# Hybrid transformer layer: latent attention, state-space scan, gated feed-forward and norms

A Trainium2 kernel in Tile, and a series of changes to it. Each change is traced through the code, then its result is given.

The kernel holds activations as channel tiles over 576 tokens and splits most fp32 operands into a high and a low part, so that a product is three matmuls summed in PSUM. The step strings `ORDER_CONV`, `ORDER_SSD`, `ORDER_ATT` and `ORDER_FFN` interleave projections, convolution, chunked scan, attention and output products. The feed-forward forms its products from seven block products per tile and accumulates the down projection partly in DRAM. Slots of tagged pools such as `tpool`, `wpool` and `cpool` rotate, and semaphores generated from tile accesses order the engines. `ISSUE` fixes issue order on the engines that it names, and the last section, which ends with the final norm and the output, runs under `manual_schedule`.

## The inputs

The reference program's inputs, by name, type and shape:

~~~text
x_prompt: float32 [1, 512, 1024]
x_sample: float32 [1, 64, 1024]
cache_mla_ckv: float32 [1, 1, 256, 128]
cache_mla_krope: float32 [1, 1, 256, 32]
state_ssm: float32 [1, 1, 8, 64, 128]
state_conv: float32 [1, 1, 3, 1024]
w_in: float32 [1, 1024, 1960]
w_uq: float32 [1, 256, 768]
w_uk: float32 [1, 128, 8, 64]
w_uv: float32 [1, 128, 8, 64]
w_out: float32 [1, 1024, 1024]
norm_mix: float32 [1, 1024]
q_norm: float32 [1, 256]
kv_norm: float32 [1, 128]
ssd_norm: float32 [1, 512]
conv_w: float32 [1, 4, 1024]
conv_b: float32 [1, 1024]
dt_bias: float32 [1, 8]
a_log: float32 [1, 8]
d_skip: float32 [1, 8]
norm_ffn: float32 [1, 1024]
w_gate: float32 [1, 1024, 2816]
w_up: float32 [1, 1024, 2816]
w_down: float32 [1, 2816, 1024]
norm_final: float32 [1024]
~~~

## The kernel

This version passes the check below. Parts that the changes do not touch are left out, as marked.

~~~python
from contextlib import ExitStack
import numpy as np
import concourse.bacc as bacc
import concourse.bass as bass
import concourse.tile as tile
from concourse import mybir
from concourse.bass_utils import run_bass_kernel_spmd
from concourse._compat import with_exitstack
F32 = mybir.dt.float32
F32R = mybir.dt.float32r
AF = mybir.ActivationFunctionType
ALU = mybir.AluOpType
AX = mybir.AxisListType.X
PSUM = bass.MemoryType.PSUM
DRAM = bass.MemoryType.DRAM
P = 128
D = 1024
KT = D // P
TP, TS = 512, 64
T = TP + TS
TH = T // 2
PAST = 256
NKEY = T + PAST
H = 8
LQ, LKV = 256, 128
NOPE, ROPE, HD = 64, 32, 64
DFF = 2816
FT = DFF // P
FH = FT // 2
EPS = 1e-6
SCALE = (NOPE + ROPE) ** -0.5
UPW = 3 + TP + 3 + TS
LAST = 18
C_NM, C_NF, C_NL, C_QN, C_KN, C_SN = 0, 8, 16, 24, 26, 27
C_CW, C_CB, C_DS, C_DB, C_AL, C_N = 31, 63, 71, 75, 83, 91
WT_XBC, WT_Z = 0, 8
SM_M = 48
ORDER_CONV = "c3 c6 D c0 c2 U K R c4 c1 c5 c7 Q"
ORDER_SSD = "z0 a4 e4 b4 a0 z2 z1 s4 e0 a1 e1 z3 b0 P g4 s0 a2 g0 b1 s1 v0 v1 e2 a3 e3 g1 p0 b2 q00 k00 k01 q01 p1 k11 s2 b3 s3 g3 g2 k10 q10"
ORDER_ATT = "q11 N S03 y0 y1 y2 S01 S02 S00 S04 S13 y3 T00 X t0 S12 S11 T02 T01 F0 S14 p2 q20 V0 k20 k21 q21 S23 S10 W0 p3 T11 S24 S22 q30 F2 T12 T10 S21 k30 q31 k31 F3 S20 t1 V1 W1 S33 S32 T20 S30 t2 T21 T22 S34 V2 W2 T32 S31 F4 F5 F7 T31 T30 t3 F6 W3 V3"
ORDER_FFN = "O0 O1 Q0 G0 O2 x0 O3 Q1 Q3 O5 x1 Q2 O4 Q4 O6 x2 O7 Q5 x3 Q7 Q6"
@with_exitstack
def hybrid_layer_kernel(ctx: ExitStack, tc: tile.TileContext, a, o):
    nc = tc.nc
    pe, act, dve, pool, sp = nc.tensor, nc.scalar, nc.vector, nc.gpsimd, nc.sync
    def open_pool(name, **kw):
        p = tc.tile_pool(name=name, reuse_waits="tile", **kw)
        return p, p.__enter__()
    def close(p):
        p.__exit__(None, None, None)
    cst = ctx.enter_context(tc.tile_pool(name="cst", bufs=1))
    tpool = ctx.enter_context(tc.tile_pool(name="tpool", bufs=7))
    wpool = ctx.enter_context(tc.tile_pool(name="wpool", bufs=7))
    midp = ctx.enter_context(tc.tile_pool(name="midp", bufs=1))
    cpool = ctx.enter_context(tc.tile_pool(name="cpool", bufs=5))
    a_, apool = open_pool("apool", bufs=4)
    y_, ypool = open_pool("ypool", bufs=4, side="right")
    dpool = ctx.enter_context(tc.tile_pool(name="dpool", bufs=1, space=DRAM))
    psA_, psA = open_pool("psA", bufs=2, space=PSUM)
    def slot(pl, tag, name, **kw):
        return pl.tile([P, 2, T], F32, tag=tag, name=name, **kw)
    def tmp(name, w=T):
        return tpool.tile([P, UPW], F32, tag="t", name=name)[:, :w]
    def halves(ap):
        return ap.rearrange("p (a b) -> p a b", a=2)
    par = cst.tile([P, C_N], F32, name="par")
    act.dma_start(par, a["par"])
    act.preload_act_table_set("natural_log_exp_and_others")
    ident = cst.tile([P, P], F32, name="ident")
    ones = cst.tile([P, P], F32, name="ones")
    pool.memset(ones, 1.0)
    epsb = midp.tile([P, 48], F32, name="epsb")[:, :1]
    pool.memset(epsb, EPS)
    nepsb = cst.tile([P, 56], F32, name="nepsb")[:, :1]
    pool.memset(nepsb, -0.5 * EPS)
    def col(c):
        return par[:, c : c + 1]
    wout = [wpool]
    def wslot(wp, name, dt=F32):
        return wp.tile([P, 1024], dt, tag="w", name=name)
    def split_weights(raw, name, wp=None):
        n = raw.shape[1]
        hi, lo = (wslot(wp or wout[0], f"{z}_{name}", F32R)[:, :n] for z in ("wh", "wl"))
        act.copy(hi, raw)
        dve.tensor_tensor(lo, raw, hi.bitcast(F32), ALU.subtract)
        return hi, lo
    def weights(src, n, name):
        raw = wslot(wpool, f"wr_{name}")
        sp.dma_start(raw[:, :n], src)
        return split_weights(raw[:, :n], name)
    UNEVEN = (slice(0, 256), slice(256, T))
    def product(ps, terms, cuts, start=True, stop=True, m=P):
        last = len(terms) - 1
        for k, ((whi, wlo), (xhi, xlo)) in enumerate(terms):
            for i, (w, x) in enumerate(((whi, xhi), (whi, xlo), (wlo, xhi))):
                for hf, cols in enumerate(cuts):
                    pe.matmul(
                        ps[:m, hf, : cols.stop - cols.start], w, x[:, cols],
                        start=start and k == 0 and i == 0, stop=stop and k == last and i == 2,
                    )
    def wk(w, k, m=P):
        return tuple(z[:, k * m : (k + 1) * m] for z in w)
    def hilo(s):
        r = s.bitcast(F32R)
        return r[:, 0], r[:, 1]
    def split_scaled(s, src, g):
        act.activation(s.bitcast(F32R)[:, 0], src, AF.Copy if g is None else AF.Identity, scale=1.0 if g is None else g)
        if g is None:
            dve.tensor_tensor(s.bitcast(F32R)[:, 1], src, s[:, 0], ALU.subtract)
        else:
            dve.scalar_tensor_tensor(s.bitcast(F32R)[:, 1], src, g, s[:, 0], ALU.mult, ALU.subtract)
    def sum_squares(ssq, src, first):
        if first:
            act.activation(ssq, src, AF.Square)
        else:
            q = tmp("sq", src.shape[1])
            act.activation(q, src, AF.Square)
            dve.tensor_tensor(ssq, ssq, q, ALU.add)
    def mm_tile(name):
        return psA.tile([P, 2, 512], F32, tag="mm", name=name)
    def channel_sums(ssq, ps):
        for hf in range(2):
            pe.matmul(ps[:, hf, :TH], ones, ssq[:, hf * TH : (hf + 1) * TH], start=True, stop=True)
        return ps
    def norm_steps(R, src, n, view=lambda z: z, eps=True, y0=None):
        w = R.shape[1] if len(R.shape) == 2 else T
        y0, nv, u = (y0 if y0 is not None and z == "y" else view(tmp(f"nr_{z}", w)) for z in "yvu")
        def first():
            act.activation(y0, src, AF.Ln, scale=1.0 / n, bias=epsb if eps else 0.0)
            dve.tensor_scalar(nv, src, -0.5 / n, -0.5 * EPS if eps else 0.0, ALU.mult, ALU.add)
            act.activation(y0, y0, AF.Exp, scale=-0.5)
            act.activation(u, y0, AF.Square)
        def second():
            dve.tensor_tensor(u, u, nv, ALU.mult)
            dve.scalar_tensor_tensor(R, u, 1.5, y0, ALU.add, ALU.mult)
        return first, second, nv
    def norm_half(R, src, n, view=lambda z: z):
        first, second, nv = norm_steps(R, src, n, view)
        first()
        second()
        return nv
    def norm_factor(R, ps, n):
        norm_half(halves(R), ps[:, :, :TH], n, halves)
    HC = [slice(hf * TH, (hf + 1) * TH) for hf in range(2)]
    NF = 3
    psS_, psS = open_pool("psS", bufs=1, space=PSUM)
    st_, st = open_pool("st", bufs=3, side="right")
    xs = []
    ssq = tmp("ssq_x")
    R1 = cst.tile([P, T], F32, name="R1")
    R1h = halves(R1)
    pss = [psS.tile([P, 2, 512], F32, name=f"ps_first{i}") for i in range(2)] + [mm_tile("ps_first2")]
    warm = mm_tile("ps_warm")
    for i in range(8):
        pe.matmul(warm[:, 0, :P], ones, ones, start=True, stop=True)
    xsd, bc, sz = (midp.tile([P, 4, T], F32, tag=z, name=z) for z in ("xsd", "bc", "sz"))
    xrs = []
    for k in range(KT):
        xr = (xsd, bc)[k // 4][:, k % 4]
        xrs.append(xr)
        sp.dma_start(xr, a["xT"][:, k])
        wr = st.tile([P, NF * P], F32, tag="raw", name=f"wr_first{k}", bufs=KT)
        wh = st.tile([P, NF * P], F32R, tag="hi", name=f"wh_first{k}")
        wl = st.tile([P, NF * P], F32R, tag="lo", name=f"wl_first{k}")
        sp.dma_start(wr, a["w_first"][:, k])
        s = slot(ypool if k < 4 else apool, "a1" if k < 4 else "a2", f"xs{k}")
        xs.append(hilo(s))
        split_scaled(s, xr, col(C_NM + k))
        (dve.tensor_copy if k == 0 else act.copy)(wh, wr)
        dve.tensor_tensor(wl, wr, wh.bitcast(F32), ALU.subtract)
        sum_squares(ssq, xr, k == 0)
        if k == KT - 1:
            with tc.high_priority(60):
                norm_factor(R1, channel_sums(ssq, mm_tile("ps_norm")), D)
        for i in range(NF):
            product(pss[i], [(wk((wh, wl), i), xs[k])], HC, start=k == 0, stop=k == KT - 1)
    close(st_)
    ck_, ckp = open_pool("ckp", bufs=1, side="right")
    ckv = ckp.tile([P, 2, NKEY], F32R, name="ckv")
    krall = ckp.tile([ROPE, NKEY], F32, name="krall")
    qk_, qkp = open_pool("qkp", bufs=1, side="right")
    qk_bufs = [
        (qkp.tile([100, 2, T], F32, name=f"qs{i}"), qkp.tile([100, 2, NKEY], F32, name=f"ks{i}")) for i in range(2)
    ]
    for z, n, v, k0 in ((0, T, -1e30, 0), (1, NKEY, 1.0, 64)):
        m = qk_bufs[0][z][96:100]
        pool.memset(m, v)
        for sign in (1, -1):
            pool.affine_select(
                out=m, in_=m, pattern=[[0, 2], [sign, n]], compare_op=ALU.is_ge, fill=0.0,
                base=-k0 if sign > 0 else k0 + 63, channel_multiplier=-128 * sign,
# ... lines 192 to 209 left out
    def small_ps(tag, name):
        return psb.tile([P, 512], F32, tag=tag, name=name)
    def norm_ps():
        return psb.tile([P, 2, 512], F32, tag="nm", name="ps_norm", bufs=1)
    def steps(order, **do):
        for z in order.split():
            do[z[0]](*(int(i) for i in z[1:]))
    def down_half(ps, terms, cols, first=True, last=True):
        for k, ((whi, wlo), (xhi, xlo)) in enumerate(terms):
            for i, (w, x) in enumerate(((whi, xhi), (whi, xlo), (wlo, xhi))):
                pe.matmul(
                    ps, w, x[:, cols], start=first and k == 0 and i == 0, stop=last and k == len(terms) - 1 and i == 2,
                )
    def in_tile(t, m=P):
        w = weights(a["w_in"][t][:, : KT * m], KT * m, f"in{t}")
        ps = mm_tile(f"ps_in{t}")
        for hf, cols in enumerate(UNEVEN):
            down_half(ps[:, hf, : cols.stop - cols.start], [(wk(w, k, m), xs[k]) for k in range(KT)], cols)
        return ps[:m]
    k1, k2, kr1, kr2, kt, qt0, qt1 = (
        rotp.tile([P, T], F32, name=z) for z in ("k1", "k2", "kr1", "kr2", "kt", "qt0", "qt1")
    )
    wsm = rotp.tile([P, KT, SM_M], F32, name="w_small")
# ... lines 233 to 263 left out
    upper = apool.tile([P, P], F32, name="upper", bufs=1)
    sp.dma_start(upper, a["upper"])
    NCH = 5
    NC8 = NCH * H
    g1 = lambda name, w=NC8: ckp.tile([P, w], F32, name=name)
# ... lines 269 to 271 left out
    cumT = ckp.tile([NC8, P], F32, name="cumT")
    cumD = dpool.tile([NC8, P], F32, name="cumD")
    def step_sizes():
# ... lines 275 to 288 left out
        dve.tensor_tensor(qq, s1, s1, ALU.mult)
        dve.tensor_scalar(acc, qq, 1.0 / 15, None, ALU.mult)
        for d in (13, 11, 9, 7, 5, 3):
            dve.scalar_tensor_tensor(acc, acc, 1.0 / d, qq, ALU.add, ALU.mult)
        dve.scalar_tensor_tensor(acc, acc, 1.0, s1, ALU.add, ALU.mult)
        dve.tensor_scalar(dt, dt, 0.0, None, ALU.max)
        dve.scalar_tensor_tensor(dt, acc, 2.0, dt, ALU.mult, ALU.add)
        pool.memset(dt[TS:, 4 * H :], 0.0)
        act.activation(ea, par[:, C_AL : C_AL + H], AF.Exp)
        dve.scalar_tensor_tensor(ch(dA), ch(dt), -1.0, ea.unsqueeze(1).to_broadcast([P, NCH, H]), ALU.mult, ALU.mult)
    def step_sums():
        pcum = small_ps("sc", "ps_cum")
        pe.matmul(pcum[:, :NC8], upper, dA, start=True, stop=True)
        dve.tensor_copy(cum, pcum[:, :NC8])
        dve.tensor_scalar(ncum, pcum[:, :NC8], -1.0, None, ALU.mult)
    def step_rows():
        pct = small_ps("sc", "ps_cumT")
        pe.transpose(pct[:NC8, :P], cum, ident)
        dve.tensor_copy(cumT, pct[:NC8, :P])
        pool.dma_start(cumD, cumT)
    hcw = apool.tile([P, 40], F32, name="hcw", bufs=1)
    dve.tensor_scalar(hcw, par[:, C_CW : C_CW + 40], 0.5, None, ALU.mult)
    hist = ypool.tile([P, 8, 3], F32, name="hist", bufs=1)
    sp.dma_start(hist, a["state_convT"])
    nconv = apool.tile([P, 8, 6], F32, name="nconv", bufs=1)
    def conv_tile(t):
        ps = in_tile(WT_XBC + t)
        up = tmp(f"up{t}", UPW)
        pool.memset(up[:, 0:3], 0.0)
        act.copy(up[:, 3 + TP : 6 + TP], hist[:, t])
        n0 = UNEVEN[1].start
        dve.tensor_tensor(up[:, 3 : 3 + n0], ps[:, 0, :n0], R1[:, :n0], ALU.mult)
        dve.tensor_tensor(up[:, 3 + n0 : 3 + TP], ps[:, 1, : TP - n0], R1[:, n0:TP], ALU.mult)
        dve.tensor_tensor(up[:, 6 + TP :], ps[:, 1, TP - n0 : T - n0], R1[:, TP:], ALU.mult)
        pool.tensor_copy(nconv[:, t, 0:3], up[:, TP : TP + 3])
        pool.tensor_copy(nconv[:, t, 3:6], up[:, UPW - 3 :])
        n = UPW - 3
        acc = tmp(f"cacc{t}", n)
        act.activation(acc, up[:, 0:n], AF.Identity, scale=hcw[:, 4 * t : 4 * t + 1], bias=hcw[:, 32 + t : 33 + t])
        for j in range(1, 4):
            dve.scalar_tensor_tensor(acc, up[:, j : j + n], hcw[:, 4 * t + j : 4 * t + j + 1], acc, ALU.mult, ALU.add)
        if t == 3:
            tc.keep_in_program_order(act.preload_act_table_set("exp_and_others"))
        th = tmp(f"cth{t}", n)
        act.activation(th, acc, AF.Tanh)
        dst = (xsd, bc)[t // 4][:, t % 4]
        dve.scalar_tensor_tensor(dst[:, :TP], th[:, :TP], 1.0, acc[:, :TP], ALU.add, ALU.mult)
        dve.scalar_tensor_tensor(dst[:, TP:], th[:, TP + 3 :], 1.0, acc[:, TP + 3 :], ALU.add, ALU.mult)
    def k_rope():
        kr = (kr1, kr2)
        c16, s16 = cs[0:16, 0], cs[0:16, 1]
        for i, (f, g, op) in enumerate(((c16, s16, ALU.subtract), (s16, c16, ALU.add))):
            dve.tensor_tensor(kr[i][0:16], k1[0:16], f, ALU.mult)
            dve.tensor_tensor(kt[0:16], k2[0:16], g, ALU.mult)
            dve.tensor_tensor(kr[i][0:16], kr[i][0:16], kt[0:16], op)
            pool.dma_start(krall[i * 16 : i * 16 + 16, :T], kr[i][0:16])
        pool.dma_start(krall[:, T:], a["cache_kropeT"])
        pool.dma_start(o["kropeT"], krall[:, :T])
# ... lines 347 to 367 left out
    def bank(tag, name):
        return (psq if tag == "sc" else psh).tile([P, 512], F32, tag=tag, name=name, bufs={"sc": 3, "pp": 3, "hm": 2}[tag])
    def product_halves(terms, cuts, name, evac, hfs=(0, 1)):
        for hf in hfs:
            ps = bank("hm", f"{name}_{hf}")
            cols = cuts[hf]
            n = cols.stop - cols.start
            for k, ((whi, wlo), (xhi, xlo)) in enumerate(terms):
                for i, (w, x) in enumerate(((whi, xhi), (whi, xlo), (wlo, xhi))):
                    pe.matmul(
                        ps[:, :n], w, x[:, cols], start=k == 0 and i == 0, stop=k == len(terms) - 1 and i == 2,
                    )
            evac(ps[:, :n], cols)
    def z_tile(t):
        w = weights(a["w_in"][WT_Z + t], 1024, f"z{t}")
        zh, th = tmp(f"zh{t}"), tmp(f"zt{t}")
        def evac(ps, cols):
            dve.scalar_tensor_tensor(zh[:, cols], ps, 0.5, R1[:, cols], ALU.mult, ALU.mult)
        product_halves([(wk(w, k), xs[k]) for k in range(KT)], UNEVEN, f"ps_z{t}", evac)
        act.activation(th, zh, AF.Tanh)
        dve.scalar_tensor_tensor(sz[:, t], th, 1.0, zh, ALU.add, ALU.mult)
    ssd_, sd = open_pool("ssd", bufs=2, side="right")
    hs = sd.tile([P, 512], F32, tag="hT", name="h_s0", bufs=3)
# ... lines 391 to 393 left out
    def chunk_a(c):
        L = P if c < 4 else TS
        t0 = c * P
        tk = slice(t0, t0 + L)
        cb = sd.tile([P, H, P], F32, tag="cumb", name=f"cumb{c}")
        sp.dma_start(cb, cumD[c * H : c * H + H].unsqueeze(0).to_broadcast([P, H, P]))
        el = sd.tile([P, H], F32, tag="el", name=f"el{c}")
        act.activation(el, cb[:, :, L - 1], AF.Exp)
        ecp = sd.tile([P, 4, P], F32, tag="ecp", name=f"ecp{c}")
# ... lines 403 to 408 left out
        xdt = sd.tile([P, 512], F32, tag="xdt", name=f"xdt{c}")
# ... lines 410 to 417 left out
        bt = sd.tile([P, 256], F32, tag="bt", name=f"bt{c}")
        act.copy(bt[:L], pb[:L, :256])
        half[c] = L, tk, cb, ecp, el, xdt, pb, bt
    def chunk_e(c):
# ... lines 422 to 426 left out
        E = sd.tile([P, H, P], F32, tag="E", name=f"E{c}")
# ... lines 428 to 430 left out
        xw = sd.tile([P, 512], F32, tag="xw", name=f"xw{c}")
# ... lines 432 to 462 left out
    def chunk_s(c):
# ... lines 464 to 468 left out
        hn = sd.tile([P, 512], F32, tag="hT", name=f"h_{c}", bufs=3)
# ... lines 470 to 481 left out
    def gate(c):
        L = P if c < 4 else TS
        tk = slice(c * P, c * P + L)
        yv = xsd[:, :, tk]
        (pool if c in (4, 0, 1) else dve).tensor_tensor(yv, yv, sz[:, :, tk], ALU.mult)
        q = tmp(f"ysq{c}", 4 * L).rearrange("p (t l) -> p t l", t=4)
        act.activation(q, yv, AF.Square)
        ps = bank("pp", f"ps_g{c}")[:, :L]
        for t in range(4):
            pe.matmul(ps, ones, q[:, t], start=t == 0, stop=t == 3)
        act.copy(ssy[:, tk], ps)
    KTILES = [(i * P, P) for i in range(4)] + [(TP, TS), (T, P), (T + P, P)]
# ... lines 494 to 517 left out
        def evac_q(ps, cols):
            for j in range(2):
                (dve.tensor_copy if j else act.copy)(qs[0:64, j, cols], ps[64 * j : 64 * j + 64])
        def evac_k(ps, cols):
            for j in range(2):
                act.copy(ks[0:64, j, cols], ps[64 * j : 64 * j + 64])
# ... lines 524 to 528 left out
    def table():
        tc.keep_in_program_order(act.preload_act_table_set("natural_log_exp_and_others"))
# ... lines 531 to 536 left out
    def soft(p, i, scs, nk):
        n = len(scs)
        mx = ap_.tile([P, 2], F32, tag="mx", name="mx", bufs=4)
        sm = ap_.tile([P, 2], F32, tag="sm", name="sm", bufs=4)
        pr = ap_.tile([P, n, nk], F32, tag=f"pr{i}", name=f"pr_{p}_{i}", bufs=2)
# ... lines 542 to 567 left out
    SBLOCKS = ((0, 0, TS), (1, TS, P), (2, TS + P, P))
    def turn(p, b0):
        bs = ((0,), (1,), (2, 3))[b0]
        w = sum(4 - b for b in bs) * P
        pt = ap_.tile([P, 2, w], F32, tag=f"pt{bs[0]}", name=f"pt{p}_{bs[0]}")
        for j in range(2):
            pp, k = bank("pp", f"ptp{p}_{bs[0]}_{j}"), 0
            for b in bs:
                pts[p, b, j] = pt[:, j, k : k + (4 - b) * P]
                for i in range(b, 4):
                    pe.transpose(pp[:, k : k + P], prs[p, i][:, j, b * P : b * P + P], ident)
                    k += P
            (dve.tensor_copy if j else act.copy)(pt[:, j], pp[:, :w])
    def turn_s(p):
        pt = ap_.tile([P, 3 * P], F32, tag="pts", name=f"pts{p}")
        pp = bank("pp", f"ptp{p}_s")
        for b, k0, kn in SBLOCKS:
            pe.transpose(pp[:kn, b * P : b * P + P], prs[p, 4][:, 0, k0 : k0 + kn], ident)
        act.copy(pt[:TS, :P], pp[:TS, :P])
        dve.tensor_copy(pt[:, P : 3 * P], pp[:, P : 3 * P])
        pts[p, 4] = pt
    def cat(p, pv, q):
        if p not in ocs:
            ocs[p] = slot(cpool, "c", f"cat_o{p}")
        o = ocs[p]
        act.copy(o.bitcast(F32R)[:, 0, q], pv)
        dve.tensor_tensor(o.bitcast(F32R)[:, 1, q], pv, o[:, 0, q], ALU.subtract)
    def values(p):
        pv = bank("pp", f"pv{p}")
        for b in range(4):
            for j in range(2):
                h = 2 * p + j
                pe.matmul(
                    pv[64 * j : 64 * j + 64, b * P :], V[b][:, h * HD : (h + 1) * HD], pts[p, b, j],
                    start=b == 0, stop=True, skip_group_check=b > 0,
                )
        cat(p, pv, slice(0, TP))
    def values_s(p):
        pv = bank("pp", f"pvs{p}")[:, :TS]
        for b, k0, kn in SBLOCKS:
            for j in range(2):
                h = 2 * p + j
                pe.matmul(
                    pv[64 * j : 64 * j + 64], V[4 + b][:kn, h * HD : (h + 1) * HD],
                    pts[p, 4][:kn, b * P + j * TS : b * P + j * TS + TS], start=b == 0, stop=b == 2,
                )
        cat(p, pv, slice(TP, T))
    w_o, begun = {}, set()
    def out_tile(hfs, t):
        terms = []
        for hf in hfs:
            if (hf, t // 2) not in w_o:
                w_o[hf, t // 2] = weights(a["w_out"][hf, t // 2], 1024, f"out{hf}_{t}")
            w = tuple(z[:, t % 2 * 512 : t % 2 * 512 + 512] for z in w_o[hf, t // 2])
            x = cat_y if hf == 0 else [hilo(ocs[k]) for k in range(4)]
            terms += [(wk(w, k), x[k]) for k in range(4)]
        begun.add(t)
        def evac(ps, cols):
            dve.tensor_tensor(x2[t][:, cols], ps, x2[t][:, cols], ALU.add)
        product_halves(terms, UNEVEN, f"ps_o{hfs[-1]}_{t}", evac)
    cat_y, x2, x2t = [], [], []
    Ry = tmp("Ry")
    def norm_y():
        for hf in range(2):
            cols = slice(hf * TH, (hf + 1) * TH)
            norm_half(Ry[:, cols], ssy[:, cols], 512)
    def cat_tile(t):
        dve.scalar_tensor_tensor(xsd[:, t], xsd[:, t], col(C_SN + t), Ry, ALU.mult, ALU.mult)
        s = slot(ypool, "a1", f"cat_y{t}")
        split_scaled(s, xsd[:, t], None)
        cat_y.append(hilo(s))
    def load_x2():
        for i2, tag in enumerate(("bc", "sz")):
            z = midp.tile([P, 4, T], F32, tag=tag, name=f"x2_{i2}")
            sp.dma_start(z, a["xT"][:, 4 * i2 : 4 * i2 + 4])
            x2t.append(z)
            x2.extend(z[:, j] for j in range(4))
    ocs = {}
    steps(
        ORDER_ATT, g=gate, N=norm_y, y=cat_tile, X=load_x2, S=scores, T=turn, t=turn_s, V=values, W=values_s,
        F=lambda t: out_tile((0,), t), **pairs,
    )
    close(att_)
    close(qk_)
    close(ck_)
    close(a_)
    w2pool = ctx.enter_context(tc.tile_pool(name="w2pool", bufs=11, reuse_waits="tile"))
    Rt = w2pool.tile([P, 16], F32, name="Rt", bufs=1)[:, :2]
    xop = ctx.enter_context(tc.tile_pool(name="xop", bufs=1, reuse_waits="tile"))
    yl = xop.tile([P, 16], F32, name="yl", bufs=1)[:, :2]
    fz = midp.tile([P, 4, T], F32, tag="xsd", name="fz")
    ss2, ss3 = fz[:, 0], fz[:, 1]
    R2, R2h = R1, R1h
    XB11, XB21, XB22, XT1, XT3, XT2, XT4 = range(7)
    xops, xall, XL = {}, [], 60
    def x_operands(kp):
        n, w = len(xops), 4096
        if n == 0:
            xall.append(xop.tile([P, 4 + 3 * w], F32, name="xop"))
        if n == 3:
            close(y_)
            pl = ctx.enter_context(tc.tile_pool(name="xop_last", bufs=1, reuse_waits="tile"))
            z = pl.tile([P, XL + w], F32, name="xop_last")[:, XL:]
        else:
            z = xall[0][:, 4 + n * w : 4 + (n + 1) * w]
        z = z.rearrange("p (a c) -> p a c", a=2)[:, :, : 7 * TH].rearrange("p a (b c) -> p a b c", b=7)
        zr = z.bitcast(F32R)
        e, d, t13, t24 = (tmp(f"xv{kp}_{i}").rearrange("p (a b) -> p a b", a=2) for i in range(4))
        for i, v in enumerate((e, d)):
            act.activation(v, halves(x2[2 * kp + i]), AF.Identity, scale=col(C_NF + 2 * kp + i))
        dve.tensor_tensor(t13[:, 0], e[:, 1], e[:, 0], ALU.subtract)
        dve.tensor_tensor(t13[:, 1], e[:, 1], d[:, 1], ALU.subtract)
        dve.tensor_tensor(t24[:, 0], d[:, 1], t13[:, 0], ALU.subtract)
        dve.tensor_tensor(t24[:, 1], d[:, 0], t24[:, 0], ALU.subtract)
        for v, r in ((e[:, :1], XB11), (d, XB21), (t13, XT1), (t24, XT2)):
            r = slice(r, r + v.shape[1])
            act.copy(zr[:, 0, r], v)
            dve.tensor_tensor(zr[:, 1, r], v, z[:, 0, r], ALU.subtract)
        xops[kp] = zr
    def gu_weights(f):
        r1, r2, s1, s2 = (wslot((w2pool, wpool)[f > 0], f"gu{f}_{z}") for z in range(4))
        sp.dma_start(r2, a["w_gu"][f, :, 1])
        gu_dma.append(sp.dma_start(r1, a["w_gu"][f, :, 0]).ins)
        l, r = (lambda z: z[:, :512]), (lambda z: z[:, 512:])
        dve.tensor_tensor(l(s1), l(r2), r(r2), ALU.add)
        dve.tensor_tensor(l(s2), l(r2), l(r1), ALU.subtract)
        dve.tensor_tensor(r(s1), l(s1), l(r1), ALU.subtract)
        dve.tensor_tensor(r(s2), r(r1), r(s1), ALU.subtract)
        a22 = wslot(w2pool, f"gu{f}_a22", F32R)
        act.copy(l(a22), r(r2))
        out = {"A22": (l(a22), r(a22))}
        for names, w in (("A11", "A12"), r1), (("S1", "S2"), s1), (("S3", "S4"), s2):
            w = split_weights(w, f"gu{f}_{names[0]}", wp=w2pool)
            for i, n in enumerate(names):
                out[n] = tuple(z[:, 512 * i : 512 * i + 512] for z in w)
        dve.tensor_tensor(r(a22), r(r2), l(a22).bitcast(F32), ALU.subtract)
        return out
    w_gu, squared, gu_dma = {}, [], []
    def square(t):
        sum_squares(ss2, x2[t], not squared)
        squared.append(t)
    def prefetch(f):
        w_gu[f] = gu_weights(f)
    def last_out(t):
        hfs = (1,) if t in begun else (0, 1)
        if t == 6:
            with tc.issue_after(gu_dma[0]):
                out_tile(hfs, t)
        else:
            out_tile(hfs, t)
    steps(ORDER_FFN, G=prefetch, O=last_out, Q=square, x=x_operands)
    KPS = tuple(int(z[1]) for z in ORDER_FFN.split() if z[0] == "x")
    PRODUCTS = (("A11", XB11), ("A12", XB21), ("S4", XB22), ("A22", XT4), ("S1", XT1), ("S2", XT2), ("S3", XT3))
    def block_product(ps, w, i, kps=KPS, first=True, last=True, onto=False):
        n, xi = PRODUCTS[i - 1]
        for kp in kps:
            (whi, wlo), x = wk(w[n], kp), xops[kp][:, :, xi]
            for j, (p, q) in enumerate(((whi, x[:, 0]), (whi, x[:, 1]), (wlo, x[:, 0]))):
                pe.matmul(
                    ps, p, q, start=not onto and first and kp == kps[0] and j == 0,
                    stop=onto or (last and kp == kps[-1] and j == 2), skip_group_check=onto,
                )
    def fbank(tag, name):
        return bank(tag, name)[:, :TH]
    prod, Ri = {}, fz[:, 2]
    def combine(i, ps, g, u):
        gl, gr, ul, ur = g[:, :TH], g[:, TH:], u[:, :TH], u[:, TH:]
        if i == 1:
            act.copy(gl, ps)
            return
        for out, other in {6: ((ul, gl),), 2: ((gl, gl),), 5: ((ur, ul),), 3: ((gr, ur),), 7: ((ur, ur), (ul, ul)), 4: ((ul, ul),)}[i]:
            dve.tensor_tensor(out, other, ps, ALU.add)
    ORDER = (1, 6, 2, 5, 3, 7, 4)
    def gu_first():
        f, w = 0, w_gu.pop(0)
        g, u = tmp(f"g{f}"), tmp(f"u{f}")
        b = [fbank(tag, f"ps_p0_{i}") for tag, i in zip(("sc", "pp", "sc", "pp", "sc", "pp", "hm"), ORDER)]
        for n, kp in enumerate(KPS[:3]):
            for ps, i in zip(b, ORDER):
                block_product(ps, w, i, [kp], n == 0, False)
        for ps, i in zip(b, ORDER):
            block_product(ps, w, i, KPS[3:], False)
# ... lines 750 to 759 left out
    def finish(f, g, u):
        act.activation(g, g, AF.Silu)
        if f in PAIRED:
            finish_pair(f, g, u)
            return
        dve.tensor_tensor(u, u, g, ALU.mult)
        s = slot(cpool, "c", f"pr{f}")
        split_scaled(s, u, None)
        prod[f] = hilo(s)
    raw_pair, pair_ops, pair_tiles, pending = {}, {}, [], []
    def finish_pair(f, g, u):
        k, second = f // 2, f % 2
        if not second:
            raw_pair[k] = slot(cpool, "c", f"up{k}")
        b = raw_pair[k]
        dve.tensor_tensor(b[:, second], u, g, ALU.mult)
        if second:
            pending.append(lambda: pair_operands(k))
    def pair_operands(k):
        b = raw_pair[k]
        if len(pair_tiles) < 2:
            pair_tiles.append(midp.tile([P, 4, T], F32, tag=("bc", "sz")[len(pair_tiles)], name=f"pair{k}"))
        z = pair_tiles[(k - 1) % 2].rearrange("p a b -> p (a b)").bitcast(F32R)
        b = b.rearrange("p a (h n) -> p (a h) n", h=2)
        d13, d4 = tmp(f"d13_{k}").rearrange("p (a n) -> p a n", a=2), tmp(f"d4_{k}", TH).unsqueeze(1)
        dve.tensor_tensor(d13, b[:, 0:2], b[:, 1:4:2], ALU.subtract)
        dve.tensor_tensor(b[:, 1], d13[:, 1], b[:, 0], ALU.subtract)
        dve.tensor_tensor(d4[:, 0], b[:, 1], b[:, 2], ALU.add)
        bh, bl = (slot(cpool, "c", f"{n}{k}").bitcast(F32R).rearrange("p a (h n) -> p (a h) n", h=2) for n in ("uph", "upl"))
        th, tl = (z[:, 896 * i + 4 : 896 * i + 4 + 3 * TH].rearrange("p (a n) -> p a n", a=3) for i in range(2))
        ops = {}
        for raw, hi, lo, names in (
            (b, bh, bl, ("B11", "T2", "B21", "B22")), (d13, th[:, 0:2], tl[:, 0:2], ("T1", "T3")), (d4, th[:, 2:], tl[:, 2:], ("T4",)),
        ):
            act.copy(hi, raw)
            dve.tensor_tensor(lo, raw, hi.bitcast(F32), ALU.subtract)
            for i, n in enumerate(names):
                ops[n] = hi[:, i], lo[:, i]
        pair_ops[k] = ops
    def gu_steps(f):
        w = w_gu.pop(f) if f in w_gu else gu_weights(f)
        g, u = tmp(f"g{f}"), tmp(f"u{f}")
        gl, gr, ul, ur = g[:, :TH], g[:, TH:], u[:, :TH], u[:, TH:]
        x, y, z = fbank("sc", f"ps_x{f}"), fbank("pp", f"ps_y{f}"), fbank("pp", f"ps_z{f}")
        def m1():
            block_product(x, w, 1)
            act.copy(gl, x)
        def m6():
            block_product(x, w, 6, onto=True)
            act.copy(ul, x)
        def m7():
            block_product(z, w, 7)
            act.copy(ur, z)
        def m2():
            block_product(y, w, 2)
            dve.tensor_tensor(gl, y, gl, ALU.add)
            dve.tensor_tensor(gl, gl, R2[:, :TH], ALU.mult)
        def m5():
            block_product(x, w, 5, onto=True)
            dve.tensor_tensor(ur, x, ur, ALU.add)
        def m4():
            block_product(z, w, 4, onto=True)
            dve.tensor_tensor(ul, z, ul, ALU.add)
        def m3():
            block_product(x, w, 3, onto=True)
            dve.tensor_tensor(gr, x, R2[:, TH:], ALU.mult)
            finish(f, g, u)
        return m1, (m4, m3), (m6, m7, m2, m5)
    wout[0] = w2pool
    acc = [dpool.tile([KT, P, T], F32, name=f"acc{i}") for i in range(2)]
    def down_plain(fs, ts):
        n = 1024 // (len(fs) * P)
        for t in ts:
            if t % n == 0:
                raw = wslot(wpool, f"wr_d{t}")
                sp.dma_start(
                    raw.rearrange("p (t c) -> p t c", t=n),
                    a["w_down"][t : t + n][:, :, fs[0] * P : (fs[-1] + 1) * P].rearrange("t p c -> p t c"),
                )
                w = split_weights(raw, f"d{t}")
            terms = [(wk(w, t % n * len(fs) + k), prod[f]) for k, f in enumerate(fs)]
            dn = tmp(f"dn{t}")
            for hf, cols in enumerate(UNEVEN):
                ps = bank(("hm", "sc", "pp")[(2 * t + hf) % 3], f"ps_d{t}")[:, : cols.stop - cols.start]
                down_half(ps, terms, cols)
                act.copy(dn[:, cols], ps)
            pool.dma_start(acc[1][t], dn)
            dve.tensor_tensor(x2[t], x2[t], Ri, ALU.mult)
            pool.dma_start(acc[0][t], x2[t])
    DOWN = {
        1: (0, 4, "B11"), 2: (0, 5, "B21"), 3: (1, 6, "B22"), 4: (0, 1, "T4"), 5: (1, 0, "T1"), 6: (1, 4, "T2"), 7: (1, 2, "T3"),
    }
    def down_steps(fs, m):
# ... lines 853 to 872 left out
        x, y, z = (fbank(tag, f"ps_d{fs[0]}_{m}") for tag in ("sc", "pp", "hm"))
        def product_of(i, ps, onto=False):
            src, b0, name = DOWN[i]
            hi, lo = w[src]
            for n, k in enumerate(ks):
                b = b0 + (n if src else 2 * n)
                xhi, xlo = pair_ops[k][name]
                for j, (p, v) in enumerate(((hi[:, b], xhi), (hi[:, b], xlo), (lo[:, b], xhi))):
                    pe.matmul(
                        ps, p, v, start=not onto and n == 0 and j == 0, stop=onto or (n == len(ks) - 1 and j == 2),
                        skip_group_check=onto,
                    )
        db, dd = (stage[i][m % 2] for i in range(2))
        da, dc = (tmp(f"{z}{fs[0]}_{m}") for z in ("da", "dc"))
        L, R = HC
        t0, t1 = 2 * m + 1, 2 * m
        def put(out, ps, sign=1.0):
            (act.copy(out, ps) if sign > 0 else act.mul(out, ps, sign))
        def send(i, out, src):
            pool.dma_start(out, src, accum_op=ALU.add)
        def m1():
            product_of(1, x)
            put(dd, x)
            send(0, acc[0][t0][:, L], dd)
        def m6():
            product_of(6, x, True)
            put(db[:, L], x, -1.0)
        def m7():
            product_of(7, z)
            put(dc[:, R], z)
        def m2():
            product_of(2, y)
            put(da[:, L], y)
        def m5():
            product_of(5, x, True)
            put(db[:, R], x, -1.0)
            send(0, acc[0][t1], db)
        def m4():
            product_of(4, z, True)
            put(dc[:, L], z)
            send(1, acc[1][t1], dc)
        def m3():
            product_of(3, x, True)
            put(da[:, R], x)
            send(1, acc[1][t0], da)
        return m1, (m4, m3), (m6, m7, m2, m5)
    CUTS = (0, 2, 6, 10, 14, LAST, FT)
    PAIRED = range(2, LAST)
    PARTS = tuple(range(i, j) for i, j in zip(CUTS, CUTS[1:]))
# ... lines 922 to 956 left out
    for i2, tag in enumerate(("bc", "sz")):
        x2t[i2] = z = midp.tile([P, 4, T], F32, tag=tag, name=f"sum_{i2}")
# ... lines 959 to 964 left out
    NL = len(prev)
    wd = [weights(a["w_dlast"][i], 1024, f"dl{i}") for i in range(NL)]
    def last_terms(t):
        return [(wk(wd[(t * NL + k) // KT], (t * NL + k) % KT), prod[f]) for k, f in enumerate(prev)]
# ... lines 969 to 971 left out
    def lbank(tag, name, i):
        return bank(tag, name)[:, : parts[i].stop - parts[i].start]
    def add(t, i, ps):
        y = x2[t][:, parts[i]]
        dve.tensor_tensor(y, ps, y, ALU.add)
    def gain(t, i):
        y = x2[t][:, parts[i]]
        act.activation(y, y, AF.Identity, scale=col(C_NL + t))
    def outs(i, t, r, rp):
        y = x2[t][:, parts[i]]
        if t == KT - 1:
            dve.scalar_tensor_tensor(y, y, col(C_NL + t), r, ALU.mult, ALU.mult)
        elif t in POOLS[i]:
            pool.tensor_tensor(y, y, rp, ALU.mult)
        else:
            dve.tensor_tensor(y, y, r, ALU.mult)
    SENDS = ((2, sp), (3, act), (4, sp), (5, act), (0, sp), (6, act), (7, sp), (1, act))
    def send(i, t, n, q):
        q.dma_start(o["yT"][:, t : t + n, parts[i]], x2t[t // 4][:, t % 4 : t % 4 + n, parts[i]])
    POOLS = ((), (0, 1))
    ORDERS = ((0, 4, 1, 5, 2, 3, 6, 7), (0, 2, 3, 1, 4, 5, 6, 7))
    OUTS = {3: (0, 1), 4: (2, 3), 5: (4,), 6: (5,), 7: (6, 7)}
# ... lines 994 to 1016 left out
    BL = [slice(b, b + P) for b in range(0, W1, P)]
    def token_sums(ps, x, start, stop):
        for b, cols in enumerate(BL):
            pe.matmul(ps[:, b : b + 1], x[:, cols], ones[:, :1], start=start and b == 0, stop=stop and b == len(BL) - 1, skip_group_check=True)
    def done(i, r, rp):
        for k, t in enumerate(ORDERS[i]):
            yield lambda: outs(i, t, r, rp)
    with tc.manual_schedule(engines={pe.engine, dve.engine, pool.engine, act.engine}):
        pn0, pn1 = lbank("sc", "ps_n3_0", 0), bank("pp", "ps_n3_1")[:, : len(BL)]
        first, second, _ = norm_steps(pn0, pn0, D, eps=False)
        q = []
        sent = [set(), set()]
        def out(i, k, r, rp):
            t = ORDERS[i][k]
            outs(i, t, r, rp)
            sent[i].add(t)
            if i == 0 and t ^ 1 in sent[i]:
                send(i, t & 6, 2, sp)
        for t in range(KT):
            p = lbank(("hm", "sc", "pp")[t % 3], f"ps_l1_{t}", 1)
            down_half(p, last_terms(t), parts[1])
            if t == 2:
                pe.matmul(pn0, ones, ss3[:, parts[0]], start=True, stop=True)
                first()
            add(t, 1, p)
            if t == 2:
                second()
                act.copy(R3[:, parts[0]], pn0)
            q.append(tmp("sq", W1))
            act.activation(q[t], x2[t][:, parts[1]], AF.Square)
            if t < KT - 1:
                gain(t, 1)
            for k in {0: (), 1: (1, 0)}.get(t, (t,) if t < KT - 1 else ()):
                pool.tensor_tensor(ss3[:, parts[1]], ss3[:, parts[1]], q[k], ALU.add)
            for k in OUTS.get(t, ()):
                out(0, k, pn0, R3[:, parts[0]])
        token_sums(pn1, ss3[:, parts[1]], True, False)
        token_sums(pn1, q[KT - 1], False, True)
        diag = tmp("diag", W1)
        first, second, _ = norm_steps(Rt, pn1, D, eps=False, y0=yl)
        first()
        second()
        warm = bank("hm", "ps_warm_last")
        for _ in range(5):
            pe.matmul(warm[:, :P], ones, ones, start=True, stop=True)
        pr1 = [lbank("sc", f"ps_r3_{z}", 1) for z in range(2)]
        for b, cols in enumerate(BL):
            if b:
                act.mul(diag[:, cols], ident, Rt[:, b : b + 1])
            else:
                dve.tensor_scalar(diag[:, cols], ident, Rt[:, b : b + 1], None, ALU.mult)
        for z in pr1:
            for cols in BL:
                pe.matmul(z[:, cols], ones, diag[:, cols], start=True, stop=True)
        act.copy(R3[:, parts[1]], pr1[1])
        for k in range(KT):
            out(1, k, pr1[0], R3[:, parts[1]])
        for t, q in SENDS:
            send(1, t, 1, q)
# ... lines 1076 to 1078 left out
def _places(text):
    for z in text.split():
        a, _, b = z.partition("-")
        yield from range(int(a), int(b or a) + 1)
def issue_in_order(tc, nc):
    engines = {"PE": nc.tensor, "DVE": nc.vector, "ACT": nc.scalar, "POOL": nc.gpsimd, "SP": nc.sync}
    info = mybir.DependencyInfo(mybir.DependencyClass.NoSync, mybir.DependencyReason.DATA)
    for name, text in ISSUE.items():
        made = [i for i in nc.cur_bb.bb.instructions if i.engine == engines[name].engine]
        order = list(_places(text))
        for a, b in zip(order, order[1:]):
            tc.add_manual_dep(made[b], made[a].name, info, reason="issue order")
ISSUE = {
# ... lines 1092 to 1175 left out
def _tables():
    inv = (1.0 / (10000.0 ** (np.arange(0, ROPE, 2, dtype=np.float32) / np.float32(ROPE)))).astype(np.float32)
    pos = np.concatenate([np.arange(TP), PAST + np.arange(TS)]).astype(np.float32)
    ang = (pos[None, :] * inv[:, None]).astype(np.float32)
    cs = np.stack([np.cos(ang), np.sin(ang)], axis=1).astype(np.float32)
    return np.tile(cs, (H, 1, 1))
def _layout(v):
# ... lines 1183 to 1189 left out
    def tile_k(cols):
        m = cols.shape[1]
        r = np.zeros((P, KT * P), cols.dtype)
        r[:, : KT * m] = cols.reshape(KT, P, m).transpose(1, 0, 2).reshape(P, KT * m)
        return r
# ... lines 1195 to 1227 left out
    ins["par"] = c(np.concatenate([
# ... lines 1229 to 1232 left out
        np.tile(f("dt_bias")[0], (P, 1)), np.tile(f("a_log")[0], (P, 1)),
# ... lines 1234 to 1238 left out
_OUTS = {
    "yT": (P, KT, T), "ckvT": (LKV, T), "kropeT": (ROPE, T), "ssm_pT": (P, 512), "ssm_sT": (P, 512), "convT": (P, 8, 6),
}
def kernel(**inputs):
    ins = _layout(inputs)
    nc = bacc.Bacc("TRN2", target_bir_lowering=False, num_devices=1)
    a = {n: nc.dram_tensor(f"in_{n}", z.shape, mybir.dt.from_np(z.dtype), kind="ExternalInput").ap() for n, z in ins.items()}
    o = {n: nc.dram_tensor(f"out_{n}", s, F32, kind="ExternalOutput").ap() for n, s in _OUTS.items()}
# ... lines 1247 to 1259 left out
~~~

## The check

Each version is built for the chip and then run in the instruction-level simulator with its race detector on. The run must end, and the outputs must be finite and agree with the reference within bounds. A version can fail by a data race (a PSUM bank conflict among them), a semaphore race, a deadlock, NaN or inf, wrong values, a read of memory that it has not written, or a refusal by the build. The simulator fills memory that was never written with NaN and refuses most reads of bytes that still belong to an earlier tile. Tile gives a tile its slot at its first write; tiles of one tag take their slots in the order in which the code first writes them, while other ready work may be reordered; a deadlock over slots is found when the kernel is built.

## Change 1, to the kernel above

~~~diff
--- before.py
+++ after.py
@@ -659,17 +659,17 @@
     ss2, ss3 = fz[:, 0], fz[:, 1]
     R2, R2h = R1, R1h
     XB11, XB21, XB22, XT1, XT3, XT2, XT4 = range(7)
-    xops, xall, XL = {}, [], 60
+    xops, xall, XL = {}, [], 63
     def x_operands(kp):
         n, w = len(xops), 4096
         if n == 0:
-            xall.append(xop.tile([P, 4 + 3 * w], F32, name="xop"))
+            xall.append(xop.tile([P, 23 + 3 * w], F32, name="xop"))
         if n == 3:
             close(y_)
             pl = ctx.enter_context(tc.tile_pool(name="xop_last", bufs=1, reuse_waits="tile"))
             z = pl.tile([P, XL + w], F32, name="xop_last")[:, XL:]
         else:
-            z = xall[0][:, 4 + n * w : 4 + (n + 1) * w]
+            z = xall[0][:, 23 + n * w : 23 + (n + 1) * w]
         z = z.rearrange("p (a c) -> p a c", a=2)[:, :, : 7 * TH].rearrange("p a (b c) -> p a b c", b=7)
         zr = z.bitcast(F32R)
         e, d, t13, t24 = (tmp(f"xv{kp}_{i}").rearrange("p (a b) -> p a b", a=2) for i in range(4))
@@ -1038,24 +1038,32 @@
             if t == 2:
                 pe.matmul(pn0, ones, ss3[:, parts[0]], start=True, stop=True)
                 first()
-            add(t, 1, p)
+            q.append(tmp("sq", W1))
+            if t == KT - 1:
+                token_sums(pn1, ss3[:, parts[1]], True, False)
+                token_sums(pn1, q[t - 1], False, False)
+            for b, cols in enumerate(BL if t == KT - 1 else [slice(0, W1)]):
+                y = x2[t][:, parts[1]][:, cols]
+                dve.tensor_tensor(y, p[:, cols], y, ALU.add)
+                act.activation(q[t][:, cols], y, AF.Square)
+                if t == KT - 1:
+                    pe.matmul(pn1[:, b : b + 1], q[t][:, cols], ones[:, :1], start=False, stop=b == len(BL) - 1, skip_group_check=True)
             if t == 2:
                 second()
-                act.copy(R3[:, parts[0]], pn0)
-            q.append(tmp("sq", W1))
-            act.activation(q[t], x2[t][:, parts[1]], AF.Square)
             if t < KT - 1:
                 gain(t, 1)
-            for k in {0: (), 1: (1, 0)}.get(t, (t,) if t < KT - 1 else ()):
+            for k in {0: (), 1: (1, 0)}.get(t, (t,) if t < KT - 2 else ()):
                 pool.tensor_tensor(ss3[:, parts[1]], ss3[:, parts[1]], q[k], ALU.add)
             for k in OUTS.get(t, ()):
                 out(0, k, pn0, R3[:, parts[0]])
-        token_sums(pn1, ss3[:, parts[1]], True, False)
-        token_sums(pn1, q[KT - 1], False, True)
         diag = tmp("diag", W1)
-        first, second, _ = norm_steps(Rt, pn1, D, eps=False, y0=yl)
-        first()
-        second()
+        nv, u = (tmp(f"nr_{z}", 2) for z in "vu")
+        act.activation(yl, pn1, AF.Ln, scale=1.0 / D)
+        dve.tensor_scalar(nv, pn1, -0.5 / D, None, ALU.mult)
+        act.activation(yl, yl, AF.Exp, scale=-0.5)
+        dve.tensor_tensor(u, nv, yl, ALU.mult)
+        dve.tensor_tensor(u, u, yl, ALU.mult)
+        dve.scalar_tensor_tensor(Rt, u, 1.5, yl, ALU.add, ALU.mult)
         warm = bank("hm", "ps_warm_last")
         for _ in range(5):
             pe.matmul(warm[:, :P], ones, ones, start=True, stop=True)
~~~

The change moves the operand offsets in `xop` and `xop_last`, sums the last tile's squares block by block into `pn1`, writes the final norm inline, and drops the copy into `R3[:, parts[0]]`. Two things are to be checked: whether `pn1` holds every tile's squares exactly once when `Ln` reads it, and whether every factor that `outs` reads for the first part has been written.

The pool adds follow `{0: (), 1: (1, 0)}.get(t, (t,) if t < KT - 2 else ())`. Tile 1 brings in `q[1]` and `q[0]`, tiles 2 to 5 bring in their own, and tiles 6 and 7 add nothing, so `ss3[:, parts[1]]` gains six tiles on top of a start that the diff does not touch. At `t == KT - 1` the first `token_sums` has `start` on `b == 0`. The Trainium skill's PSUM page says that this clears the written-bits of the whole bank, so columns 0 and 1 are both overwritten. `q[6]` and the two blocks of `q[7]` follow with `start` false and add. `Ln` reads `pn1` after them: eight tiles, each once.

In `outs` the operand `rp` is read only under `t in POOLS[i]`, and `POOLS = ((), (0, 1))` is empty for part 0. Every output of that part multiplies by `r`, which is `pn0`. `second()` writes `pn0` at `t == 2`, and `OUTS` begins at 3. The dropped copy had no reader. `R3[:, parts[1]]` is still copied from `pr1[1]` before part 1 is sent out. The inline lines give `(nv * yl * yl + 1.5) * yl`, as `norm_steps` does. The slices of `xop` still end at the tile's width, `23 + 3 * w`, and that of `xop_last` at `XL + w`.

Verdict: it passes the check.

Result: the version passed the check.

## Change 2, to the kernel above

~~~diff
--- before.py
+++ after.py
@@ -621,10 +621,15 @@
             w = tuple(z[:, t % 2 * 512 : t % 2 * 512 + 512] for z in w_o[hf, t // 2])
             x = cat_y if hf == 0 else [hilo(ocs[k]) for k in range(4)]
             terms += [(wk(w, k), x[k]) for k in range(4)]
-        begun.add(t)
         def evac(ps, cols):
-            dve.tensor_tensor(x2[t][:, cols], ps, x2[t][:, cols], ALU.add)
+            y = x2[t][:, cols]
+            if hfs[0]:
+                dve.tensor_tensor(y, ps, y, ALU.add)
+            else:
+                dve.tensor_tensor(y, ps, Ry[:, cols], ALU.mult)
         product_halves(terms, UNEVEN, f"ps_o{hfs[-1]}_{t}", evac)
+        if not hfs[0]:
+            pool.dma_start(x2[t], a["xT"][:, t], accum_op=ALU.add)
     cat_y, x2, x2t = [], [], []
     Ry = tmp("Ry")
     def norm_y():
~~~

The change makes `out_tile` write product times `Ry` into `x2[t]` when its first half is 0, adds `xT` by an accumulating DMA, and removes `begun.add(t)`. Two things are to be checked: whether `last_out` picks from `begun` exactly the halves still missing for each tile, and whether `cat_tile` and `evac` together apply `Ry` once to the y half and to nothing else.

`begun` starts as `set()`, and with `begun.add(t)` gone nothing fills it. `last_out` therefore takes `(0, 1)` for all eight tiles, although `ORDER_ATT` has run half 0 for 0, 2, 3, 4, 5, 7 and 6. Every `w_o[0, ...]` pair gains readers in `ORDER_FFN`.

`wpool` has seven slots of tag `"w"`. F0, F2 and F4 load `w_o[0, 0]`, `w_o[0, 1]` and `w_o[0, 2]`. Their raw tiles are freed, but three `hi` and three `lo` tiles stay for O0 to O5: six slots. F7 puts its raw tile in the seventh, and `act.copy(hi, raw)` needs an eighth. The raw tile is freed only after that copy. The first pair is freed by O1, whose products queue for the two `"hm"` banks behind O0. O0 ends only with `w_o[1, 0]`, whose tiles have the same tag and are first written after F7's `hi`. The circle is closed.

`cat_tile` already multiplies by `Ry`. `evac` applies it to the y half again, and to the attention half under `(0, 1)`. Those values would be wrong too, but the build stops at the slots first.

Verdict: it deadlocks.

Result: the version deadlocked.

~~~text
DeadlockException: Deadlock detected!
Tile wh_out0_7_2669 (needed by I-2671, InstTensorCopy from kernel.py::84) is waiting for a slot of tag 'w' of pool 'wpool' (bufs=7); all of that tag's slots are held by wh_out0_0_2112, wh_out0_2_2300, wh_out0_4_2605, wl_out0_0_2113, wl_out0_2_2301, wl_out0_4_2606, wr_out0_7_2667.
Tile sc3_3_1_2465 (needed by I-2466, InstMatmult from kernel.py::559) is waiting for a slot of tag 'sc' of pool 'psQ' (bufs=3); all of that tag's slots are held by sc2_0_0_2421, sc2_0_1_2423, sc3_3_0_2463.
If the tiles on a line above must be live at the same time, raise bufs= for their tag or give some of them another tag.
  line 1252, in kernel: with tile.TileContext(nc, schedule_with_timeline_sim=True) as tc:
~~~

## Change 3, on top of change 1

~~~diff
--- before.py
+++ after.py
@@ -1056,14 +1056,12 @@
                 pool.tensor_tensor(ss3[:, parts[1]], ss3[:, parts[1]], q[k], ALU.add)
             for k in OUTS.get(t, ()):
                 out(0, k, pn0, R3[:, parts[0]])
+        token_sums(pn1, ss3[:, parts[1]], True, False)
+        token_sums(pn1, q[KT - 1], False, True)
         diag = tmp("diag", W1)
-        nv, u = (tmp(f"nr_{z}", 2) for z in "vu")
-        act.activation(yl, pn1, AF.Ln, scale=1.0 / D)
-        dve.tensor_scalar(nv, pn1, -0.5 / D, None, ALU.mult)
-        act.activation(yl, yl, AF.Exp, scale=-0.5)
-        dve.tensor_tensor(u, nv, yl, ALU.mult)
-        dve.tensor_tensor(u, u, yl, ALU.mult)
-        dve.scalar_tensor_tensor(Rt, u, 1.5, yl, ALU.add, ALU.mult)
+        first, second, _ = norm_steps(Rt, pn1, D, eps=False, y0=yl)
+        first()
+        second()
         warm = bank("hm", "ps_warm_last")
         for _ in range(5):
             pe.matmul(warm[:, :P], ones, ones, start=True, stop=True)
~~~

The change adds two `token_sums` calls on `pn1` after the loop, which keeps its own block sums, and replaces the inline norm by `norm_steps`. Two things are to be checked: whether `pn1` holds the squares of all eight tiles exactly once when `first()` reads it, and whether `norm_steps` with `y0=yl` gives `Rt` the factor that the inline instructions gave.

At `t == KT - 1` the loop has put three things into `pn1`: `ss3[:, parts[1]]` with the squares of tiles 0 to 5, `q[6]` by `token_sums(pn1, q[t - 1], False, False)`, and the blocks of `q[7]`. The new `token_sums(pn1, ss3[:, parts[1]], True, False)` then has `start` on `b == 0`. The Trainium skill's PSUM page states that such a matmul clears the written-bits of the whole bank and overwrites its output, and that a later matmul overwrites where the bit is clear. Columns 0 and 1 now hold `ss3` alone. The second new call adds `q[7]`. `q[6]` is in neither, because the pool adds stop at `t < KT - 2`. Tile 6, 128 of 1024 channels, is missing when `first()` reads `pn1`.

`norm_steps` takes `Ln`, `Exp`, the square of `yl` times `nv`, then `(u + 1.5) * y0`, the same factor as the inline lines gave. It is applied to about seven eighths of the sum, so `Rt` is about 1.07 times its right value. `diag` and `pr1` carry it to every token of `parts[1]`, an error of about seven percent there.

Verdict: it gives wrong values.

Result: the version gave wrong values.

~~~text
output 0 (1, 512, 1024): relative error 4.325e-02 (under 2e-2 is asked for); farthest at (0, 415, 357): -35.84701156616211 for -32.823795318603516
output 1 (1, 64, 1024): relative error 6.857e-02 (under 2e-2 is asked for); farthest at (0, 21, 828): -36.87976837158203 for -33.818389892578125
output 2 (1, 1, 512, 128): relative error 4.440e-07 (under 2e-2 is asked for); farthest at (0, 0, 78, 14): 8.551529884338379 for 8.551538467407227
output 3 (1, 1, 512, 32): relative error 4.401e-07 (under 2e-2 is asked for); farthest at (0, 0, 34, 4): 1.014975666999817 for 1.0149728059768677
output 4 (1, 1, 8, 64, 128): relative error 3.613e-06 (under 2e-2 is asked for); farthest at (0, 0, 6, 17, 4): 1.7088667154312134 for 1.7088727951049805
[cut]
~~~
